# A change to a kernel

A Trainium2 kernel in raw Bass. Each change is traced through the code before it is run; then its result is given, and at the end why.

## The inputs

From the reference program:

~~~python
D_MODEL = 1024
BATCH = 1
SEQ = 1024
DEPTH = 1
N_META = 16
MIX_WIDTH = D_MODEL
MIX_A = MIX_WIDTH // 2
MIX_B = MIX_WIDTH - MIX_A
N_POOL_GROUPS = 4
POOL_GROUP_DIM = MIX_A // N_POOL_GROUPS
POOL_WINDOWS = (2, 4, 8, 16)
N_CONV_HEADS = 8
CONV_WIDTH = 3
MIX_IN = MIX_A + 3 * MIX_B
N_PEER_HEADS = 8
N_KEYS = 128
N_EXPERTS = N_KEYS * N_KEYS
D_QUERY = 256
D_QUERY_HALF = D_QUERY // 2
PEER_TOPK = 16
TOKEN_BLOCK = 128
EPS = 1e-6
kernel_name = "hymba_pool_shortconv_peer_layer"
_drawn_inputs = setup_inputs
def setup_inputs(seed: int = 0) -> dict:
    key = jax.random.key(seed)
    ks = jax.random.split(key, 16)
    f32 = jnp.float32
    nrm = lambda k, shape, scale: jax.random.normal(k, shape, f32) * scale
    gain = lambda k, shape: 1.0 + 0.02 * jax.random.normal(k, shape, f32)
    return {
        "x": jax.random.normal(ks[0], (BATCH, SEQ, D_MODEL), f32),
        "meta_tokens": nrm(ks[1], (N_META, D_MODEL), 1.0),
        "norm_mix_g": gain(ks[2], (DEPTH, D_MODEL)),
        "w_in": nrm(ks[3], (DEPTH, D_MODEL, MIX_IN), D_MODEL ** -0.5),
        "pool_w": nrm(ks[4], (DEPTH, N_POOL_GROUPS, POOL_GROUP_DIM, POOL_GROUP_DIM), POOL_GROUP_DIM ** -0.5),
        "pool_scale": 1.0 + 0.1 * jax.random.normal(ks[5], (DEPTH, MIX_A), f32),
        "conv_w": nrm(ks[6], (DEPTH, CONV_WIDTH, MIX_B), CONV_WIDTH ** -0.5),
        "norm_a_g": gain(ks[7], (DEPTH, MIX_A)),
        "norm_b_g": gain(ks[8], (DEPTH, MIX_B)),
        "w_out": nrm(ks[9], (DEPTH, MIX_WIDTH, D_MODEL), MIX_WIDTH ** -0.5),
        "norm_ffn_g": gain(ks[10], (DEPTH, D_MODEL)),
        "w_query": nrm(ks[11], (DEPTH, D_MODEL, N_PEER_HEADS * D_QUERY), D_MODEL ** -0.5),
        "sub_keys": nrm(ks[12], (DEPTH, N_PEER_HEADS, 2, N_KEYS, D_QUERY_HALF), D_QUERY_HALF ** -0.5),
        "expert_u": nrm(ks[13], (DEPTH, N_EXPERTS, D_MODEL), D_MODEL ** -0.5),
        "expert_v": nrm(ks[14], (DEPTH, N_EXPERTS, D_MODEL), 0.5),
        "norm_final_g": gain(ks[15], (D_MODEL,)),
    }
def setup_inputs(seed=0):
    import zlib
    import numpy as np
    out = dict(_drawn_inputs(seed))
    spreads = {}
    factors = {'meta_tokens': 2.734,
     'norm_a_g': 30.076,
     'norm_b_g': 31.472,
     'norm_final_g': 23.553,
     'norm_ffn_g': 16.868}
    for name, (base, spread) in spreads.items():
        noise = np.random.default_rng([zlib.crc32(name.encode()), seed]).standard_normal(out[name].shape)
        drawn = base * np.exp(spread * noise) if base else spread * noise
        out[name] = __import__('jax').numpy.asarray(drawn.astype(out[name].dtype))
    for name, factor in factors.items():
        out[name] = (out[name] * factor).astype(out[name].dtype)
    return out
~~~

## The kernel

This version passes the check below. Parts that the changes do not touch are left out, as marked.

~~~python
import concourse.bass as bass
from concourse import mybir
from concourse.alu_op_type import AluOpType as ALU
from contextlib import ExitStack
import numpy as np
FP32 = mybir.dt.float32
U32 = mybir.dt.uint32
BF16 = mybir.dt.bfloat16
ACT = mybir.ActivationFunctionType
AX = mybir.AxisListType
P = 128
D = 1024
KD = D // P
SEQ, META = 1024, 16
GW = 256
GT = GW // P
GRPS = SEQ // GW
COLS = GW + META
TILES = SEQ // P
NG = 4
HEADS, KEYS, TOPK = 8, 128, 16
HP = 2 * HEADS
HK = HEADS * TOPK
EPS = 1e-6
LOWEST = -3.0e38
BASE = (0, 256, 512, 768)
DENSE_TILES = 4
DT = DENSE_TILES * P
GATHERED = TILES - DENSE_TILES
GATHERED_RANK = {0: 0, 3: 1, 6: 2, 7: 3}
SCATTER_RANK = 1
DENSE_RANK = {2: 0, 4: 1, 5: 2}
TABLED = len(DENSE_RANK)
DENSE_PLACE = {SCATTER_RANK: 0, **{r: 1 + t for r, t in DENSE_RANK.items()}}
TILE = [BASE[r // GT] // P + r % GT for r in range(TILES)]
DENSE_TILE = [TILE[r] for r in DENSE_PLACE]
GATHERED_TILE = [TILE[r] for r in GATHERED_RANK]
DENSE_OF = [[r for r in DENSE_PLACE if r // GT == n] for n in range(GRPS)]
SUB = 2 * P
WSLOTS = 4
RING = 8
PAIRS = 4
CAND = 64
HOTS = 8
HOTBUFS = 3
BATCHES = TABLED * P // HOTS
CHUNK = 32
STAGES = 2
CHUNKS = DT // CHUNK
FIRST_CHUNK = P // CHUNK
TABLE_CHUNKS = CHUNKS - FIRST_CHUNK
ZEROED = 4
GJ = 4
HALF_GROUPS = KEYS // GJ
VJ = 8
GROUPS = KEYS // VJ
SUMS = 2 * DENSE_TILES
USLOTS = 4
GSLOTS = VJ + 2
EARLY = GSLOTS
BETWEEN = 6
ROUTES_AFTER = 3
AFTER_BATCH = [8 * x + 5 for x in range(BETWEEN)]
FILL = [[(f"conv{g}", 4.0) for g in range(4)] + [("gate", gate), ("y", y), ("outp", outp), ("query", query)]
        for gate, y, outp, query in ((0.0, 0.0, 0.0, 0.0), (4.0, 22.0, 10.0, 68.0), (4.0, 22.0, 10.0, 68.0), (0.0, 15.0, 0.0, 66.0))]
HOT_FILL = 1.0
DENSE_SPEED = 1.0
FIRST_FILL = 42.0
KEYS_ROWS = 3
def program(nc, hT, x_rows, w_all, sub_keys, pool_w, small, rows_g, expert_u, expert_v, uT, out):
    h2_d = nc.dram_tensor("h2_scratch", (TILES, P, D), FP32, kind="Internal").ap()
    xf_d = nc.dram_tensor("xf_scratch", (TILES, P, D), FP32, kind="Internal").ap()
    xfT_d = nc.dram_tensor("xfT_scratch", (P, KD, DT), FP32, kind="Internal").ap()
    g_d = nc.dram_tensor("gate_tables", (HALF_GROUPS, P, CHUNKS, GJ * CHUNK), FP32, kind="Internal").ap()
# ... lines 75 to 109 left out
    ROWS = [("u", 0), ("u", 1), ("v", 0), ("u", 2), ("v", 1), ("u", 3), ("v", 2), ("v", 3)]
    first_row = {s: HK * i for i, s in enumerate(ROWS)}
    LAST_ROW = HK * len(ROWS)
    ctx = ExitStack()
    with ctx:
        def sb(name, shape, dt=FP32):
            return ctx.enter_context(nc.sbuf_tensor(name, shape, dt))
        def sem(name):
            return ctx.enter_context(nc.semaphore(name))
        ARENA = 34528
        arena = sb("arena", [P, ARENA])
        def at(offset, *shape):
            n = int(np.prod(shape))
            assert offset + n <= ARENA, (offset, shape)
            v = arena[:, offset:offset + n]
            return v.rearrange("p (a b) -> p a b", a=shape[0]) if len(shape) == 2 else v
# ... lines 126 to 128 left out
        SQ = 12288 + 2 * KD * COLS
        sq, h2b = at(SQ, KD, COLS), at(SQ, GT, D)
        PROJ = SQ + KD * COLS
# ... lines 132 to 134 left out
        REST = PROJ + 20 * COLS + D
# ... lines 136 to 144 left out
        hots = at(12288, HOTBUFS * 2 * HOTS, KEYS).rearrange("p (c s t) j -> p c s t j", c=HOTBUFS, s=2)
        tables = at(18432, STAGES * KEYS, CHUNK).rearrange("p (c j) t -> p c j t", c=STAGES)
        routeT = at(26624, 3, TABLED * P)
# ... lines 148 to 165 left out
        ones = sb("ones", [P, P])
        iota = sb("iota", [P, KEYS])
# ... lines 168 to 191 left out
        psum = ctx.enter_context(nc.psum_tensor("pairs", [P, PAIRS, 1024], FP32))
# ... lines 193 to 236 left out
        exped = sem("exped")
        row_in = [sem(f"row_in{i}") for i in range(RING)]
        rows_used = sem("rows_used")
        gelu_done = sem("gelu_done")
        h3_ready = sem("h3_ready")
        root_done = sem("root_done")
        out_ready = sem("out_ready")
        out_kept = sem("out_kept")
        s_shifted = sem("s_shifted")
        s_exped = sem("s_exped")
        s_gates = sem("s_gates")
        zero_ready = sem("zero_ready")
        zeroed = sem("zeroed")
        scattered = sem("scattered")
        d_shifted = sem("d_shifted")
        d_exped = sem("d_exped")
        d_gates = sem("d_gates")
        turned = sem("turned")
        turned_out = sem("turned_out")
        hot_first = sem("hot_first")
        hot_gated = sem("hot_gated")
        table_full = sem("table_full")
        table_out = sem("table_out")
        table_kept = [sem(f"table_kept{i}") for i in range(STAGES)]
        first_kept = sem("first_kept")
        xfT_in = sem("xfT_in")
        u_in = [sem(f"u_in{i}") for i in range(USLOTS)]
        v_in = [sem(f"v_in{i}") for i in range(VJ)]
        g_in = [sem(f"g_in{i}") for i in range(2)]
        s_full = sem("s_full")
        act_ready = sem("act_ready")
        w_ready = sem("w_ready")
        o_full = sem("o_full")
        o_added = sem("o_added")
        d_h2_in = sem("d_h2_in")
        d_root = sem("d_root")
        d_out = sem("d_out")
        def full(step):
            return position[step] + 1
        def width(n):
            return COLS if n == 0 else GW
        def empty(step):
            return emptied_count[position[step]]
        def of_tile(d, t):
            return d[t, :, :]
        g_flat = g_d.rearrange("g p c n -> (g p c n)").unsqueeze(1)
        zeros = junk[:].rearrange("p a b -> p (a b)").bitcast(FP32)[:, 0:FIRST_CHUNK * GJ * CHUNK]
        LAST_STEP = len(steps)
        ACT_STEPS = evictor.count("act")
        COST = {"keys": 6.8, "cands": 1.4, "pairs": 6.2, "digits": 3.7, "pick": 5.4, "keep": 1.2, "spread": 1.5, "route": 1.0, "row": 1.35}
        PLACES_US = 10.0
        def ranking_of(r):
            return ([("keys", r, q) for q in range(4)] + [("cands", r, 0)] + [("pairs", r, q) for q in range(2)]
                    + [("digits", r, 0), ("pick", r, 0), ("keep", r, 0)])
        def ranking_of_two(r, keys):
            one, two = ranking_of(r), ranking_of(r + 1)
            return one[:8] + two[:keys] + one[8:] + two[keys:]
        plan, to_rank, ranked = {}, [], set()
        rows, since_digits = 0, 0.0
        def take(us):
            nonlocal rows, since_digits
            got, spent = [], 0.0
            since_digits += 100.0
            while spent < us:
                row_ready = rows < 2 * HK and list(GATHERED_RANK)[rows // HK] in ranked
                if to_rank and not (to_rank[0][0] == "pick" and since_digits < PLACES_US):
                    unit = to_rank.pop(0)
# ... lines 304 to 316 left out
        TURN_US, QUERY_US = 17.0, 14.2
        def step_at(n, where, us):
            if where == "query":
                i = int((us - TURN_US) // QUERY_US)
                return ("query", n, min(i, 3)) if i >= 0 else ("turn", n, GT - 1)
            return {"conv0": ("bcv", n, 1), "conv1": ("bcv", n, 2), "conv2": ("bcv", n, 3), "conv3": ("bcv", n, 4),
                    "gate": ("bcv", n, 5), "y": ("pool", n, 0) if n < GRPS - 1 else ("turn", n, GT - 1), "outp": ("ynorm", n, 0)}[where]
# ... lines 324 to 375 left out
        for i, (unit, c) in enumerate(zip(late, cost)):
# ... lines 377 to 383 left out
            else:
                order.append(unit)
            if held and done + 2 < len(items) and all(k == "sum" for k, _, _ in items[done:done + 3]):
                order.append(held.pop())
            if i < first_fill:
                continue
            share = (c - cost[first_fill]) / (cost[-1] - cost[first_fill])
            until = min(len(items), VJ + int((len(items) - VJ) * share * DENSE_SPEED))
            order += items[done:until]
            done = until
        order += items[done:]
        for t in reversed(range(DENSE_TILES)):
            at_item = order.index(("sum", GROUPS - 1, min(2 * t + 3, SUMS - 1)))
            order.insert(at_item + 1, ("dense_out", t, 0))
        order.append(("finish", tail, 0))
        beside = {x: [] for x in range(KEYS)}
        x, early = 0, [t for t in range(2) if first_row["u", t] + HK <= rows]
        for kind, a, b in order:
            if kind == "gate":
                x = a
            elif kind == "row" and (a + 1) % HK == 0 and ROWS[a // HK][0] == "u":
                if early is None:
                    beside[x].append(("dots", ROWS[a // HK][1]))
                else:
                    early.append(ROWS[a // HK][1])
            elif kind == "digits":
                beside[x].append(("places", a))
            elif kind == "keys" and (a, b) == (TILES - 1, 3):
                beside[x] += [("exp", 0)] + [("dots", t) for t in early]
                early = None
            elif kind == "keep" and a == TILES - 1:
                beside[x].append(("exp", 1))
            elif kind == "total":
                beside[x].append(("root", a))
            elif kind == "finish":
                beside[x].append(("store", a))
            elif kind == "sum" and a == GROUPS - 1 and b % 2 == 1:
                beside[x].append(("dense_root", b // 2))
        block = ctx.enter_context(nc.Block())
        @block.sync
        def _(sp):
            def load_x(n):
                if n >= 2:
                    sp.wait_ge(pe_step, full(("query", n - 2, 3)))
                    if DENSE_OF[n - 2]:
                        sp.wait_ge(xfT_kept[n - 2], 16 * len(DENSE_OF[n - 2]))
                sp.dma_start(xnT[n % 2][:, :, 0:GW], hT[:, :, BASE[n] + META:BASE[n] + COLS]).then_inc(xT_loaded[n], 16)
            loads = [0]
            def load_w():
                k = loads[0]
                loads[0] += 1
                if k >= WSLOTS:
                    _, by, count = uses[k - WSLOTS]
                    sp.wait_ge(pe_step if by == "step" else w_freed, count)
                sp.dma_start(wslot[k % WSLOTS].rearrange("p k n -> p (k n)"), w_all[uses[k][0], :, :]).then_inc(w_loaded[k % WSLOTS], 16)
            for s in range(2):
                sp.dma_start(xnT[0][:, s * NG:(s + 1) * NG, :], hT[:, s * NG:(s + 1) * NG, BASE[0]:BASE[0] + COLS]).then_inc(x_first[s], 16)
# ... lines 441 to 447 left out
            for n in range(GRPS):
                for i in range(20 if n + 1 < GRPS else 18):
                    load_w()
                    if i == 0 and 2 <= n + 1 < GRPS:
                        load_x(n + 1)
            sp.wait_ge(pe_step, LAST_STEP)
            for n in range(GRPS):
                if DENSE_OF[n]:
                    sp.wait_ge(xfT_kept[n], 16 * len(DENSE_OF[n]))
            sp.dma_start(xfT, xfT_d).then_inc(xfT_in, 16)
            def load_u(x):
                if x >= USLOTS:
                    sp.wait_ge(s_full, x - USLOTS + 1)
                sp.dma_start(uslot[:, x % USLOTS, :], uT[x, :, :]).then_inc(u_in[x % USLOTS], 16)
            def load_v(g, j):
                if g > 0:
                    sp.wait_ge(o_full, g * SUMS)
                x = g * VJ + j
                sp.dma_start(vrows[:, j, :], v_rows[:, x * D:(x + 1) * D]).then_inc(v_in[j], 16)
            def load_gates(h):
                if h >= 2:
                    sp.wait_ge(w_ready, GJ * (h - 2) + GJ)
                sp.dma_start(gtab[h % 2].rearrange("p c j t -> p c (j t)"), g_d[h, :, :, :]).then_inc(g_in[h % 2], 16)
            for x in range(USLOTS):
                load_u(x)
            next_u = USLOTS
            for c in range(TABLE_CHUNKS):
                while next_u - USLOTS < BETWEEN and AFTER_BATCH[next_u - USLOTS] < (c + 1) * (CHUNK // HOTS):
                    load_u(next_u)
                    next_u += 1
                sp.wait_ge(table_out, (c + 1) * (CHUNK // 4))
                to, of = g_d[:, :, FIRST_CHUNK + c, :].rearrange("g p n -> p g n"), tables[:, c % STAGES].rearrange("p (g j) t -> p g (j t)", j=GJ)
                if c < TABLE_CHUNKS - 1:
                    sp.dma_start(to, of).then_inc(table_kept[c % STAGES], 16)
                else:
                    sp.dma_start(to[:, 0:2], of[:, 0:2]).then_inc(first_kept, 16)
                    sp.dma_start(to[:, 2:], of[:, 2:]).then_inc(table_kept[c % STAGES], 16)
            sp.wait_ge(table_full, 2 * BATCHES)
            for j in range(3):
                load_v(0, j)
            def stage_kept(c):
                sp.wait_ge(table_kept[c], 16 * ((TABLE_CHUNKS - 1 - c) // STAGES + 1))
            last_stage = (TABLE_CHUNKS - 1) % STAGES
            assert last_stage == STAGES - 1
            for c in range(last_stage):
                stage_kept(c)
            sp.wait_ge(first_kept, 16)
            sp.wait_ge(scattered, 16 * HK)
            load_gates(0)
            for j in range(3, VJ):
                load_v(0, j)
            stage_kept(last_stage)
            load_gates(1)
            for t in range(DENSE_TILES):
                sp.dma_start(sums[:, t, :], of_tile(h2_d, DENSE_TILE[t])).then_inc(d_h2_in, 16)
            while next_u < EARLY + USLOTS:
                load_u(next_u)
                next_u += 1
            pending = []
            for kind, a, b in dense:
                if kind == "tile":
                    if EARLY <= a < KEYS - USLOTS:
                        load_u(a + USLOTS)
                    if pending:
                        load_v(*pending.pop(0))
                    if a % GJ == 0 and 0 < a and a // GJ + 1 < HALF_GROUPS:
                        load_gates(a // GJ + 1)
                elif b == SUMS - 1 and a + 1 < GROUPS:
                    for j in range(3):
                        load_v(a + 1, j)
                    pending = [(a + 1, j) for j in range(3, VJ)]
            for t in range(DENSE_TILES):
                sp.wait_ge(d_out, t + 1)
                sp.dma_start(of_tile(out, DENSE_TILE[t]), sums[:, t, :]).then_inc(out_kept, 16)
        @block.gpsimd
        def _(pool):
            pool.wait_ge(const_dve, 1)
            nc.gpsimd.affine_select(out=ident[:], in_=ident[:], compare_op=ALU.is_equal, fill=0.0, base=0,
                                    pattern=[[-1, P]], channel_multiplier=1).then_inc(const_pool, 1)
            nc.gpsimd.iota(iota[:], [[1, KEYS]], base=0, channel_multiplier=0,
                           allow_small_or_imprecise_dtypes=True).then_inc(const_pool, 1)
            nc.gpsimd.iota(token_u[:, 0:1], [[0, 1]], base=0, channel_multiplier=1).then_inc(const_pool, 1)
            nc.gpsimd.memset(zeros, 0.0).then_inc(zero_ready, 1)
            head_after = [rows_by[1 if h < 3 else 2] + RING - 1 for h in range(HEADS)]
            def scatter(h):
                if h == 0:
                    pool.wait_ge(zeroed, 16 * ZEROED)
                    pool.wait_ge(s_gates, 1)
                else:
                    pool.wait_ge(scattered, 16 * TOPK * h)
                for k in range(h * TOPK, (h + 1) * TOPK):
                    nc.gpsimd.indirect_dma_start(out=g_flat, out_offset=bass.IndirectOffsetOnAxis(ap=place[:, k:k + 1], axis=0),
                                                 in_=gate[:, k:k + 1], in_offset=None, compute_op=ALU.add).then_inc(scattered, 16)
            def load_xf(t):
                rank = list(GATHERED_RANK)[t]
                pool.wait_ge(kept[rank % GT], 32 * (rank // GT + 1))
                if t >= 2:
                    pool.wait_ge(rows_used, first_row["u", t - 2] + HK)
                pool.dma_start(xf[:, t % 2, :], of_tile(xf_d, GATHERED_TILE[t])).then_inc(xf_in[t % 2], 16)
            for i, (table, t) in enumerate(ROWS):
                if table == "u":
                    load_xf(t)
                    if t == 2:
                        pool.wait_ge(routed, GATHERED)
                        pool.dma_start(g_final, rows_g[:, D:2 * D]).then_inc(g_final_in, 16)
                    pool.wait_ge(routed, t + 1)
                else:
                    if t == 0:
                        pool.wait_ge(keyed, 4 * TILES)
                    else:
                        pool.wait_ge(rows_used, first_row["v", t - 1] + 1)
                    pool.dma_start(h2, of_tile(h2_d, GATHERED_TILE[t])).then_inc(h2_in, 16)
                for k in range(HK):
                    r = HK * i + k
                    if r >= RING:
                        pool.wait_ge(rows_used, r - RING + 1)
                    nc.gpsimd.indirect_dma_start(out=ring[:, r % RING, :], out_offset=None, in_=expert_u if table == "u" else expert_v,
                                                 in_offset=bass.IndirectOffsetOnAxis(ap=idx[:, t, k:k + 1], axis=0)).then_inc(row_in[r % RING], 16)
                    for h in range(HEADS):
                        if head_after[h] == r:
                            scatter(h)
        @block.tensor
        def _(pe):
            pe.wait_ge(const_dve, 2)
            pe.wait_ge(const_pool, 2)
            used = [0]
            def next_w():
                k = used[0]
                used[0] += 1
                pe.wait_ge(w_loaded[k % WSLOTS], 16 * (k // WSLOTS) + 16)
                return wslot[k % WSLOTS]
            def chunk(out_, w, c, xn):
                for k in range(KD):
                    last = nc.tensor.matmul(out_, w[:, k, c * P:(c + 1) * P], xn[:, k, :], start=(k == 0), stop=(k == KD - 1))
                return last
            for s, (kind, n, i) in enumerate(steps):
                pair = psum[:, s % PAIRS, :]
                if s >= PAIRS:
                    pe.wait_ge(emptied[evictor[s - PAIRS]], emptied_count[s - PAIRS])
                if kind == "sumsq":
                    parts = KD if n == 0 else 2
                    for k in range(parts):
                        if n == 0 and k % NG == 0:
                            pe.wait_ge(x_squared, 2 if k else 1)
                        elif n > 0 and k == 0:
                            pe.wait_ge(x_added, n)
                        last = nc.tensor.matmul(pair[:, 0:width(n)], ones[:], sq[:, k, 0:width(n)], start=(k == 0), stop=(k == parts - 1))
                elif kind == "pa":
                    if i % 2 == 0:
                        w = next_w()
                    for k in range(KD):
                        if i == 0:
                            pe.wait_ge(xn_ready, KD * n + k + 1)
                        last = nc.tensor.matmul(pair[:, 0:width(n)], w[:, k, i % 2 * P:(i % 2 + 1) * P], xnT[n % 2][:, k, 0:width(n)],
                                                start=(k == 0), stop=(k == KD - 1))
# ... lines 603 to 606 left out
                elif kind == "pool":
                    if n == 0:
                        pe.wait_ge(const_in, 48)
                    for g in range(NG):
                        pe.wait_ge(pooled, n * NG + g + 1)
                        last = nc.tensor.matmul(pair[:, g * GW:(g + 1) * GW], poolw[:, g, :], yT[:, g, :], start=True, stop=True)
                elif kind == "ynorm":
                    pe.wait_ge(y_added, n + 1)
                    for c in range(2):
                        last = nc.tensor.matmul(pair[:, c * GW:(c + 1) * GW], ones[:], sq[:, c * NG, 0:GW], start=True, stop=True)
                elif kind == "outp":
# ... lines 618 to 620 left out
                    for q in range(2):
                        for k in range(NG):
                            if t == 0 and q == 0:
                                pe.wait_ge(y_ready, KD * n + NG * half + k + 1)
                            last = nc.tensor.matmul(pair[:, q * 512:(q + 1) * 512], yT[:, NG * (1 - half) + k, t * P:(t + 1) * P],
                                                    w_out[q].rearrange("p k n -> p (k n)")[:, k * 512:(k + 1) * 512],
                                                    start=(k == 0), stop=(k == NG - 1))
                elif kind == "turn":
                    pe.wait_ge(xf_ready, n * GT + i + 1)
                    for k in range(KD):
                        last = nc.tensor.transpose(pair[:, k * P:(k + 1) * P], xfb[:, i, k * P:(k + 1) * P], ident[:])
                elif kind == "query":
                    if i == 0:
                        pe.wait_ge(act_emptied, empty(("turn", n, GT - 1)))
                    for c in range(4):
                        if c % 2 == 0:
# ... lines 637 to 640 left out
                elif kind == "route":
                    pe.wait_ge(d_gates, 1)
                    for m in range(3):
                        last = nc.tensor.transpose(pair[:, m * P:(m + 1) * P], route[:, m, 0, :], ident[:])
                elif kind == "score":
                    if i == 0:
                        pe.wait_ge(act_emptied, empty(("query", n, 3)))
                    t, m = i // 2, i % 2
                    for c in range(HEADS):
                        hp = m * HEADS + c
                        q = projb[:, hp, META + t * P:META + (t + 1) * P] if hp < 12 else abuf[n % 2][:, hp - 12, t * P:(t + 1) * P]
                        last = nc.tensor.matmul(pair[:, c * KEYS:(c + 1) * KEYS], q, skT[:, hp * KEYS:(hp + 1) * KEYS], start=True, stop=True)
                last.then_inc(pe_step, 1)
            pe.wait_ge(act_emptied, ACT_STEPS)
            def turn_routes(t):
                for m in range(3):
                    last = nc.tensor.transpose(bank[4 + t][:, m * P:(m + 1) * P], route[:, m, t, :], ident[:])
                last.then_inc(turned, 1)
            def score_tile(x):
                pe.wait_ge(u_in[x % USLOTS], 16 * (x // USLOTS) + 16)
                if x >= 4:
                    pe.wait_ge(act_ready, x - 3)
                for k in range(KD):
                    last = nc.tensor.matmul(score_bank[x], uslot[:, x % USLOTS, k * P:(k + 1) * P], xfT[:, k, :],
                                            start=(k == 0), stop=(k == KD - 1))
                last.then_inc(s_full, 1)
            for b in range(BATCHES):
                c = b % HOTBUFS
                pe.wait_ge(hot_gated, b + 1)
                if b % 2 == 1:
                    pe.wait_ge(hot_first, b // 2 + 1)
                for m in range(2):
                    if 2 * b + m >= 4:
                        pe.wait_ge(table_out, 2 * b + m - 3)
                    for q in range(4):
                        last = nc.tensor.matmul(g_bank[(2 * b + m) % 4][:, q * KEYS:(q + 1) * KEYS], hots[:, c, 0, 4 * m + q, :],
                                                hots[:, c, 1, 4 * m + q, :], start=True, stop=True)
                    last.then_inc(table_full, 1)
                if b == ROUTES_AFTER:
                    pe.wait_ge(d_gates, 2)
                    for t in range(1, TABLED):
                        turn_routes(t)
                if b in AFTER_BATCH:
                    x = AFTER_BATCH.index(b)
                    if x == 0:
                        pe.wait_ge(xfT_in, 16)
                        pe.wait_ge(turned_out, TABLED - 1)
                    score_tile(x)
            for x in range(BETWEEN, EARLY):
                score_tile(x)
            pe.wait_ge(table_out, 2 * BATCHES)
            for kind, a, n in dense:
                if kind == "tile":
                    if a >= EARLY:
                        score_tile(a)
                else:
                    g, t, half = a, n // 2, n % 2
                    if g == 0 and n == 0:
                        pe.wait_ge(act_ready, EARLY)
                    if g * SUMS + n >= 4:
                        pe.wait_ge(o_added, g * SUMS + n - 3)
                    for j in range(VJ):
                        x = g * VJ + j
                        if n == 0:
                            pe.wait_ge(v_in[j], 16 * g + 16)
                            pe.wait_ge(w_ready, x + 1)
                        last = nc.tensor.matmul(o_bank[n % 4], gated[:, x % GSLOTS, t * P:(t + 1) * P], vrows[:, j, half * 512:(half + 1) * 512],
                                                start=(j == 0), stop=(j == VJ - 1))
                    last.then_inc(o_full, 1)
        @block.scalar
        def _(act):
            act.wait_ge(const_dve, 3)
            def square_x(n):
                act.wait_ge(xT_loaded[n], 16)
                if n >= 2:
                    for t in range(GT):
                        act.wait_ge(kept[t], 32 * (n - 1))
                nc.scalar.activation(sq[:, :, 0:GW], xnT[n % 2][:, :, 0:GW], ACT.Square).then_inc(x_squared, 1)
            def load_xt(n, t):
                if t == 0:
                    act.wait_ge(conv_done, NG * n + NG)
                elif n > 0:
                    act.wait_ge(dve_emptied, empty(("outp", n - 1, GT - 1)))
                act.dma_start(xt[t], of_tile(x_rows, BASE[n] // P + t)).then_inc(xt_loaded[t], 16)
            def spread_after(step):
                if step == exp_after:
                    act.wait_ge(s_shifted, 1)
                    nc.scalar.activation(gate[:], gate[:], ACT.Exp).then_inc(s_exped, 1)
            def pick_places(r):
                act.wait_ge(digits_ready, r + 1)
                if r == 0:
                    act.wait_ge(place16_ready, 1)
                for a in range(TOPK):
                    last = nc.scalar.activation(pick_hot[:, a], digit[:].rearrange("p h s k -> p k (h s)"),
                                                ACT.Square, scale=32.0, bias=place16[:, a:a + 1])
                last.then_inc(hot_ready, 1)
            def picked_after(step):
                for r in picks_after.get(step, ()):
                    pick_places(r)
# ... lines 740 to 744 left out
            for kind, n, i in steps:
                if kind == "outp":
                    if i >= GT:
# ... lines 748 to 750 left out
                        act.drain()
                        nc.scalar.activation(col[:, 5 + t:6 + t], col[:, 1 + t:2 + t], ACT.Sqrt, bias=eps, scale=1.0 / D).then_inc(std_ready, 1)
                    spread_after((kind, n, i))
                    picked_after((kind, n, i))
                    continue
                if kind == "ynorm":
                    act.wait_ge(y_summed, n + 1)
                    nc.scalar.activation(ycol[:, 1, :], ycol[:, 0, :], ACT.Sqrt, bias=eps, scale=1.0 / (NG * P)).then_inc(y_root, 1)
                    picked_after((kind, n, i))
                    continue
# ... lines 761 to 769 left out
                if kind == "pool":
# ... lines 771 to 775 left out
                    for g in range(NG):
                        act.wait_ge(conv_done, NG * n + g + 1)
                        nc.scalar.activation(yT[:, NG + g, :], projb[:, 2 * g + 1, 0:GW], ACT.Copy, scale=g_ab[:, NG + g:NG + g + 1]).then_inc(y_ready, 1)
                act.wait_ge(pe_step, full((kind, n, i)))
                pair = psum[:, position[kind, n, i] % PAIRS, :]
                halves = pair.rearrange("p (c t) -> p c t", c=2)[:, :, 0:width(n)]
                if kind == "sumsq":
                    if n > 0:
                        act.wait_ge(xn_ready, KD * n)
                    nc.scalar.activation(std[:, 0:width(n)], pair[:, 0:width(n)], ACT.Sqrt, bias=eps, scale=1.0 / D).then_inc(act_emptied, 1)
                elif kind == "pa":
                    if n > 0 and i == 0:
# ... lines 788 to 792 left out
                elif kind == "pool":
                    for g in range(NG):
                        nc.scalar.activation(yT[:, g, :], pair[:, g * GW:(g + 1) * GW], ACT.Copy, scale=g_pool[:, g:g + 1]).then_inc(y_ready, 1)
                    for g in range(NG):
                        last = nc.scalar.activation(sq[:, g, 0:GW], pair[:, g * GW:(g + 1) * GW], ACT.Square, scale=pscale[:, g:g + 1])
# ... lines 798 to 803 left out
                elif kind == "query":
                    to = projb[:, 4 * i:4 * i + 4, META:COLS] if i < 3 else abuf[n % 2][:, :, 0:GW]
                    nc.scalar.activation(to, pair.rearrange("p (c t) -> p c t", c=4), ACT.Copy).then_inc(act_emptied, 1)
                    for rank in DENSE_OF[n] if i == 0 else ():
                        t = rank % GT
# ... lines 809 to 811 left out
                elif kind == "route":
                    nc.scalar.activation(routeT[:, :, 0:P], pair[:, 0:3 * P].rearrange("p (m k) -> p m k", m=3), ACT.Copy).then_inc(act_emptied, 1)
                elif kind == "score":
                    nc.scalar.activation(scores[i // 2][:, (i % 2) * D:(i % 2 + 1) * D], pair, ACT.Copy).then_inc(act_emptied, 1)
                spread_after((kind, n, i))
                picked_after((kind, n, i))
                if (kind, n, i) == ("query", GRPS - 1, 1):
                    act.wait_ge(d_shifted, TABLED - 1)
                    nc.scalar.activation(route[:, 2, 0:TABLED - 1, :], route[:, 2, 0:TABLED - 1, :], ACT.Exp).then_inc(d_exped, 1)
                if kind == "bcv" and n == 0 and i < ZEROED:
                    g = HALF_GROUPS // ZEROED
                    act.wait_ge(zero_ready, 1)
                    act.dma_start(g_d[i * g:(i + 1) * g, :, 0:FIRST_CHUNK, :].rearrange("g p c n -> p g (c n)"),
                                  zeros.unsqueeze(1).to_broadcast([P, g, FIRST_CHUNK * GJ * CHUNK])).then_inc(zeroed, 16)
            for n in range(GRPS):
                if DENSE_OF[n]:
                    act.wait_ge(xfT_kept[n], 16 * len(DENSE_OF[n]))
            for t in range(GT):
                act.wait_ge(kept[t], 32 * GRPS)
            def turn_out(t):
                act.wait_ge(turned, t)
                nc.scalar.activation(routeT[:, :, t * P:(t + 1) * P], bank[4 + t][:, 0:3 * P].rearrange("p (m k) -> p m k", m=3), ACT.Copy).then_inc(turned_out, 1)
            def first_hots(b):
                c = b % HOTBUFS
                if b >= HOTBUFS:
                    act.wait_ge(table_full, 2 * (b - HOTBUFS) + 2)
                for t in range(HOTS):
                    nc.scalar.activation(hots[:, c, 0, t, :], iota[:], ACT.Square, scale=-1.0, bias=routeT[:, 0, b * HOTS + t:b * HOTS + t + 1])
                act.drain()
                nc.scalar.activation(hots[:, c, 0], hots[:, c, 0], ACT.Relu, scale=-4.0, bias=ones[:, 0:1]).then_inc(hot_first, 1)
            def gelu_tile(x):
                if x >= GSLOTS:
                    act.wait_ge(o_full, SUMS * ((x - GSLOTS) // VJ + 1))
                act.wait_ge(s_full, x + 1)
                nc.scalar.activation(gated[:, x % GSLOTS, :], score_bank[x], ACT.Gelu).then_inc(act_ready, 1)
            first_hots(1)
            act.wait_ge(d_shifted, TABLED)
            nc.scalar.activation(route[:, 2, TABLED - 1, :], route[:, 2, TABLED - 1, :], ACT.Exp).then_inc(d_exped, 1)
            for b in range(BATCHES):
                if b - 1 in AFTER_BATCH:
                    gelu_tile(AFTER_BATCH.index(b - 1))
                if b % 2 == 1 and b + 2 < BATCHES:
                    first_hots(b + 2)
                for m in range(2):
                    n = 2 * b + m
                    c, q = n // (CHUNK // 4), n % (CHUNK // 4)
                    if q == 0 and c >= STAGES:
                        act.wait_ge(table_kept[c % STAGES], 16 * (c // STAGES))
                    act.wait_ge(table_full, n + 1)
                    nc.scalar.activation(tables[:, c % STAGES, :, 4 * q:4 * q + 4],
                                         g_bank[n % 4].rearrange("p (t j) -> p j t", t=4), ACT.Copy).then_inc(table_out, 1)
                if b == ROUTES_AFTER:
                    for t in range(1, TABLED):
                        turn_out(t)
                    act.drain()
            for x in range(KEYS):
                if x >= BETWEEN:
                    gelu_tile(x)
                for kind, t in beside[x]:
                    if kind == "places":
                        pick_places(t)
# ... lines 873 to 881 left out
                    elif kind == "root":
                        act.wait_ge(h3_ready, t + 1)
                        nc.scalar.activation(junk_a, accs[t][:, 0, :], ACT.Square, accum_out=col[:, 9:10])
                        act.drain()
                        nc.scalar.activation(col[:, 10:11], col[:, 9:10], ACT.Sqrt, bias=eps, scale=1.0 / D).then_inc(root_done, 1)
                    elif kind == "store":
                        act.wait_ge(out_ready, t + 1)
                        act.dma_start(of_tile(out, GATHERED_TILE[t]), accs[t][:, 1, :]).then_inc(out_kept, 16)
                    elif kind == "dense_root":
                        act.wait_ge(o_added, SUMS * (GROUPS - 1) + 2 * t + 2)
                        nc.scalar.activation(junk_a, sums[:, t, :], ACT.Square, accum_out=col[:, 1 + t:2 + t])
                        act.drain()
                        nc.scalar.activation(col[:, 5 + t:6 + t], col[:, 1 + t:2 + t], ACT.Sqrt, bias=eps, scale=1.0 / D).then_inc(d_root, 1)
            act.wait_ge(out_kept, 16 * TILES)
        @block.vector
        def _(dve):
            nc.vector.memset(ident[:], 1.0).then_inc(const_dve, 1)
            nc.vector.memset(ones[:], 1.0).then_inc(const_dve, 1)
            nc.vector.memset(eps, EPS).then_inc(const_dve, 1)
            def act_has(kind, n, i):
                dve.wait_ge(act_emptied, empty((kind, n, i)))
# ... lines 903 to 922 left out
            def candidates(r):
                sums_of = cand[:].rearrange("p (h c) -> p h c", c=CAND)
                both = tops_of[r][:].rearrange("p (h s) k -> p h s k", s=2)
                one, two = both[:, :, 0, :], both[:, :, 1, :]
                for start, a, na, nb in ((0, 0, 1, 16), (16, 1, 3, 8), (40, 4, 4, 4), (56, 8, 8, 1)):
                    shape = [P, HEADS, na, nb]
                    nc.vector.tensor_tensor(sums_of[:, :, start:start + na * nb].rearrange("p h (a b) -> p h a b", a=na),
                                            one[:, :, a:a + na].unsqueeze(3).to_broadcast(shape),
                                            two[:, :, 0:nb].unsqueeze(2).to_broadcast(shape), ALU.add)
                dve.drain()
# ... lines 933 to 972 left out
            def pick(r):
                dve.wait_ge(hot_ready, r + 1)
                nc.vector.tensor_tensor(pick_hot, topf[:].unsqueeze(2).to_broadcast([P, TOPK, TOPK, HP]), pick_hot, ALU.subtract)
                dve.drain()
                n = TOPK // 2
                while n > 1:
                    nc.vector.tensor_tensor(pick_hot[:, 0:n], pick_hot[:, 0:n], pick_hot[:, n:2 * n], ALU.max)
                    dve.drain()
                    n //= 2
                one, two = (pick_hot[:, a].rearrange("p k (h s) -> p k h s", s=2) for a in range(2))
                nc.vector.tensor_tensor(half_i[:].rearrange("p s (h k) -> p k h s", h=HEADS), one, two, ALU.max)
                dve.drain()
# ... lines 985 to 1010 left out
            def gathered_row(r):
                (table, t), k, slot = ROWS[r // HK], r % HK, r % RING
                row = ring[:, slot, :]
                dve.wait_ge(row_in[slot], 16 * (r // RING) + 16)
                if r >= 2:
                    dve.wait_ge(rows_used, r - 1)
# ... lines 1017 to 1029 left out
                if k == 1:
                    nc.vector.tensor_scalar(to[:, 1, :], row, weight[:, 1:2], None, ALU.mult).then_inc(rows_used, 1)
                else:
                    nc.vector.scalar_tensor_tensor(out=to[:, k % 2, :], in0=row, scalar=weight[:, k:k + 1], in1=h2 if k == 0 else to[:, k % 2, :],
                                                   op0=ALU.mult, op1=ALU.add).then_inc(rows_used, 1)
            def normalise(e, groups):
                nc.vector.tensor_reduce(gsum[:, 0, 0:groups], e, AX.X, ALU.add)
                dve.drain()
                nc.vector.reciprocal(gsum[:, 1, 0:groups], gsum[:, 0, 0:groups])
                dve.drain()
                return nc.vector.tensor_tensor(e, e, gsum[:, 1, 0:groups].unsqueeze(2).to_broadcast([P, groups, TOPK]), ALU.mult)
# ... lines 1041 to 1098 left out
            def fill(n, where):
                for u in plan[n, where]:
                    unit(*u)
            def norm_x(n):
                act_has("sumsq", n, 0)
                r = std[:, 0:width(n)]
                nc.vector.reciprocal(r, r)
                dve.drain()
                for k in range(KD):
                    x = xnT[n % 2][:, k, 0:width(n)]
                    nc.vector.scalar_tensor_tensor(out=x, in0=x, scalar=g_mix[:, k:k + 1],
                                                   in1=r, op0=ALU.mult, op1=ALU.mult).then_inc(xn_ready, 1)
# ... lines 1111 to 1140 left out
            def add_x(n):
                dve.wait_ge(x_squared, n + 2)
                nc.vector.tensor_tensor(sq[:, 0:4, 0:GW], sq[:, 0:4, 0:GW], sq[:, 4:8, 0:GW], ALU.add)
                dve.drain()
                nc.vector.tensor_tensor(sq[:, 0:2, 0:GW], sq[:, 0:2, 0:GW], sq[:, 2:4, 0:GW], ALU.add).then_inc(x_added, 1)
            def conv_gate(n, g):
                act_has("bcv", n, 4 + g // 2)
                v = projb[:, 2 * g + 1, 0:GW]
                nc.vector.tensor_tensor(v, v, projb[:, 8 + g, META:COLS], ALU.mult).then_inc(conv_done, 1)
            def add_y(n):
                dve.wait_ge(squares, n + 1)
                s = sq.rearrange("p (c k) t -> p c k t", c=2)[:, :, :, 0:GW]
                for c in range(2):
                    nc.vector.tensor_tensor(s[:, c, 0:2], s[:, c, 0:2], s[:, c, 2:4], ALU.add)
                dve.drain()
                nc.vector.tensor_tensor(s[:, :, 0], s[:, :, 0], s[:, :, 1], ALU.add).then_inc(y_added, 1)
            def roots_y(n):
                step = ("ynorm", n, 0)
                pair = psum[:, position[step] % PAIRS, :]
                dve.wait_ge(pe_step, full(step))
                for i in range(2 * GT):
                    over = tA[:, 0:2 * P] if i < GT else tB[:, 0:2 * P]
                    last = nc.vector.tensor_tensor_reduce(out=over[:, i % GT * P:(i % GT + 1) * P], in0=pair[:, i * P:(i + 1) * P], in1=ident[:],
                                                          scale=1.0, scalar=0.0, op0=ALU.mult, op1=ALU.add, accum_out=ycol[:, 0, i:i + 1])
                last.then_inc(y_summed, 1)
# ... lines 1166 to 1179 left out
            def norm_h(n, t):
                dve.wait_ge(std_ready, GT * n + t + 1)
                nc.vector.reciprocal(col[:, 11 + t:12 + t], col[:, 5 + t:6 + t])
                dve.drain()
                if n > 0:
                    dve.wait_ge(kept[t], 32 * n)
                    dve.wait_ge(pe_step, full(("turn", n - 1, t)))
                nc.vector.scalar_tensor_tensor(out=xfb[:, t, :], in0=h2b[:, t, :], scalar=col[:, 11 + t:12 + t],
                                               in1=g_ffn, op0=ALU.mult, op1=ALU.mult).then_inc(xf_ready, 1)
# ... lines 1189 to 1191 left out
            dve.wait_ge(const_pool, 2)
            nc.vector.tensor_scalar(place16[:], iota[:, 0:TOPK], -32.0, None, ALU.mult).then_inc(place16_ready, 1)
            dve.wait_ge(const_pool, 3)
            nc.vector.tensor_scalar(token_u[:, 1:2], token_u[:, 0:1], 5, None, ALU.logical_shift_right)
# ... lines 1196 to 1227 left out
            for b in range(BATCHES):
                c = b % HOTBUFS
                if b == 0:
                    act_has("route", GRPS - 1, 0)
                    dve.wait_ge(pe_step, full(("query", GRPS - 2, 3)))
                    for n in range(GRPS):
                        if DENSE_OF[n]:
                            dve.wait_ge(xfT_kept[n], 16 * len(DENSE_OF[n]))
                elif b == 1:
                    dve.wait_ge(pe_step, full(("query", GRPS - 1, 3)))
                elif b == 2:
                    dve.wait_ge(act_emptied, ACT_STEPS)
                    for t in range(GT):
                        dve.wait_ge(kept[t], 32 * GRPS)
                elif b % (P // HOTS) == 0:
                    dve.wait_ge(turned_out, b // (P // HOTS))
                if b >= HOTBUFS:
                    dve.wait_ge(table_full, 2 * (b - HOTBUFS) + 2)
                if b % 2 == 0:
                    nc.vector.tensor_tensor(hots[:, c, 0], iota[:].unsqueeze(1).to_broadcast([P, HOTS, KEYS]),
                                            routeT[:, 0, b * HOTS:(b + 1) * HOTS].unsqueeze(2).to_broadcast([P, HOTS, KEYS]), ALU.is_equal)
                for t in range(HOTS):
                    k = b * HOTS + t
                    last = nc.vector.tensor_scalar(hots[:, c, 1, t, :], iota[:], routeT[:, 1, k:k + 1], routeT[:, 2, k:k + 1], ALU.is_equal, ALU.mult)
                last.then_inc(hot_gated, 1)
                if b == ROUTES_AFTER - 1:
                    dve.wait_ge(d_exped, 2)
                    normalise(route[:, 2, 1:TABLED, :].rearrange("p t (h k) -> p (t h) k", h=HEADS), (TABLED - 1) * HEADS).then_inc(d_gates, 1)
                fill("hots", b)
            for u in order:
                unit(*u)
def kernel(x, meta_tokens, norm_mix_g, w_in, pool_w, pool_scale, conv_w, norm_a_g, norm_b_g, w_out, norm_ffn_g,
           w_query, sub_keys, expert_u, expert_v, norm_final_g):
    import concourse.bacc as bacc
    from concourse.bass_utils import run_bass_kernel_spmd
    a = lambda v: np.asarray(v)
    tiles_first = lambda w: np.ascontiguousarray(w.reshape(KD, P, -1).transpose(1, 0, 2))
# ... lines 1265 to 1268 left out
    small = np.concatenate([per_partition(a(norm_mix_g)[0]), per_partition(a(pool_scale)[0]),
                            per_partition(a(conv_w)[0].reshape(-1)), per_partition(a(norm_a_g)[0]),
                            per_partition(a(norm_b_g)[0])], axis=1)
    rows_g = np.concatenate([a(norm_ffn_g)[0], a(norm_final_g)])[None, :].repeat(P, axis=0)
    chunks = [0, 1, 2, 3, 8, 12, 9, 13, 10, 14, 11, 15, 4, 5, 6, 7]
    w_in_by_use = a(w_in)[0].reshape(D, 16, P)[:, chunks, :].reshape(D, 16 * P)
    halves = tiles_first(a(w_out)[0]).reshape(P, 2, NG, 2, 512)[:, ::-1]
    w_out_pieces = halves.transpose(1, 3, 0, 2, 4).reshape(4, P, KD * SUB)
    arrays = {
        "hT": tiles_first(h.T),
        "x": x2.reshape(TILES, P, D),
        "w_all": np.concatenate([pieces(w_in_by_use), w_out_pieces, pieces(a(w_query)[0])], axis=0),
        "sub_keys": a(sub_keys)[0].transpose(3, 0, 1, 2).reshape(P, HP * KEYS),
        "pool_w": a(pool_w)[0].transpose(1, 0, 2).reshape(P, NG * P),
        "small": small,
# ... lines 1284 to 1290 left out
    args = [nc.dram_tensor(n, v.shape, mybir.dt.from_np(v.dtype), kind="ExternalInput").ap() for n, v in arrays.items()]
    result = nc.dram_tensor("out", (TILES, P, D), FP32, kind="ExternalOutput").ap()
# ... lines 1293 to 1296 left out
~~~

## The check

Each version is built for the chip and then run in the instruction-level simulator with its race detector on. The run must end, and the outputs must be finite and agree with the reference within bounds. A version can fail by a data race, a semaphore race, a deadlock, NaN or inf, wrong values, a read of memory that it has not written, or a refusal by the build. The simulator fills memory that was never written with NaN and refuses most reads of bytes that still belong to an earlier tile.

## Change 1, to the kernel above

~~~diff
--- before.py
+++ after.py
@@ -253,7 +253,8 @@
         d_gates = sem("d_gates")
         turned = sem("turned")
         turned_out = sem("turned_out")
-        hot_first = sem("hot_first")
+        hot_act = sem("hot_act")
+        hot_pool = sem("hot_pool")
         hot_gated = sem("hot_gated")
         table_full = sem("table_full")
         table_out = sem("table_out")
@@ -419,6 +420,12 @@
                 beside[x].append(("store", a))
             elif kind == "sum" and a == GROUPS - 1 and b % 2 == 1:
                 beside[x].append(("dense_root", b // 2))
+        BY_ACT = [b for b in range(BATCHES) if b == 1 or b % 4 == 2]
+        BY_POOL = [b for b in range(BATCHES) if b % 2 == 1 and b > 1]
+        rows_then = [rows + sum(len(plan["hots", c]) for c in range(b + 1)) - sum(len(plan["hots", c]) for c in range(BATCHES)) for b in range(BATCHES)]
+        hots_before = {}
+        for b in BY_POOL:
+            hots_before.setdefault(rows_then[b - 3] + RING, []).append(b)
         block = ctx.enter_context(nc.Block())
         @block.sync
         def _(sp):
@@ -481,7 +488,8 @@
                     sp.dma_start(to, of).then_inc(table_kept[c % STAGES], 16)
                 else:
                     sp.dma_start(to[:, 0:2], of[:, 0:2]).then_inc(first_kept, 16)
-                    sp.dma_start(to[:, 2:], of[:, 2:]).then_inc(table_kept[c % STAGES], 16)
+                    sp.dma_start(to[:, 2:HALF_GROUPS // 2], of[:, 2:HALF_GROUPS // 2]).then_inc(first_kept, 16)
+                    sp.dma_start(to[:, HALF_GROUPS // 2:], of[:, HALF_GROUPS // 2:]).then_inc(table_kept[c % STAGES], 16)
             sp.wait_ge(table_full, 2 * BATCHES)
             for j in range(3):
                 load_v(0, j)
@@ -496,8 +504,9 @@
             load_gates(0)
             for j in range(3, VJ):
                 load_v(0, j)
+            sp.wait_ge(first_kept, 32)
+            load_gates(1)
             stage_kept(last_stage)
-            load_gates(1)
             for t in range(DENSE_TILES):
                 sp.dma_start(sums[:, t, :], of_tile(h2_d, DENSE_TILE[t])).then_inc(d_h2_in, 16)
             while next_u < EARLY + USLOTS:
@@ -544,6 +553,13 @@
                 if t >= 2:
                     pool.wait_ge(rows_used, first_row["u", t - 2] + HK)
                 pool.dma_start(xf[:, t % 2, :], of_tile(xf_d, GATHERED_TILE[t])).then_inc(xf_in[t % 2], 16)
+            def first_hots(b):
+                c = b % HOTBUFS
+                pool.wait_ge(table_full, 2 * (b - HOTBUFS) + 2)
+                if b // (P // HOTS) > 0:
+                    pool.wait_ge(turned_out, b // (P // HOTS))
+                nc.gpsimd.tensor_tensor(hots[:, c, 0], iota[:].unsqueeze(1).to_broadcast([P, HOTS, KEYS]),
+                                        routeT[:, 0, b * HOTS:(b + 1) * HOTS].unsqueeze(2).to_broadcast([P, HOTS, KEYS]), ALU.is_equal).then_inc(hot_pool, 1)
             for i, (table, t) in enumerate(ROWS):
                 if table == "u":
                     load_xf(t)
@@ -559,6 +575,8 @@
                     pool.dma_start(h2, of_tile(h2_d, GATHERED_TILE[t])).then_inc(h2_in, 16)
                 for k in range(HK):
                     r = HK * i + k
+                    for b in hots_before.get(r, ()):
+                        first_hots(b)
                     if r >= RING:
                         pool.wait_ge(rows_used, r - RING + 1)
                     nc.gpsimd.indirect_dma_start(out=ring[:, r % RING, :], out_offset=None, in_=expert_u if table == "u" else expert_v,
@@ -667,8 +685,10 @@
             for b in range(BATCHES):
                 c = b % HOTBUFS
                 pe.wait_ge(hot_gated, b + 1)
-                if b % 2 == 1:
-                    pe.wait_ge(hot_first, b // 2 + 1)
+                if b in BY_ACT:
+                    pe.wait_ge(hot_act, BY_ACT.index(b) + 1)
+                elif b in BY_POOL:
+                    pe.wait_ge(hot_pool, BY_POOL.index(b) + 1)
                 for m in range(2):
                     if 2 * b + m >= 4:
                         pe.wait_ge(table_out, 2 * b + m - 3)
@@ -838,7 +858,7 @@
                 for t in range(HOTS):
                     nc.scalar.activation(hots[:, c, 0, t, :], iota[:], ACT.Square, scale=-1.0, bias=routeT[:, 0, b * HOTS + t:b * HOTS + t + 1])
                 act.drain()
-                nc.scalar.activation(hots[:, c, 0], hots[:, c, 0], ACT.Relu, scale=-4.0, bias=ones[:, 0:1]).then_inc(hot_first, 1)
+                nc.scalar.activation(hots[:, c, 0], hots[:, c, 0], ACT.Relu, scale=-4.0, bias=ones[:, 0:1]).then_inc(hot_act, 1)
             def gelu_tile(x):
                 if x >= GSLOTS:
                     act.wait_ge(o_full, SUMS * ((x - GSLOTS) // VJ + 1))
@@ -850,8 +870,8 @@
             for b in range(BATCHES):
                 if b - 1 in AFTER_BATCH:
                     gelu_tile(AFTER_BATCH.index(b - 1))
-                if b % 2 == 1 and b + 2 < BATCHES:
-                    first_hots(b + 2)
+                if b + 1 in BY_ACT:
+                    first_hots(b + 1)
                 for m in range(2):
                     n = 2 * b + m
                     c, q = n // (CHUNK // 4), n % (CHUNK // 4)
@@ -1243,7 +1263,7 @@
                     dve.wait_ge(turned_out, b // (P // HOTS))
                 if b >= HOTBUFS:
                     dve.wait_ge(table_full, 2 * (b - HOTBUFS) + 2)
-                if b % 2 == 0:
+                if b % 4 == 0:
                     nc.vector.tensor_tensor(hots[:, c, 0], iota[:].unsqueeze(1).to_broadcast([P, HOTS, KEYS]),
                                             routeT[:, 0, b * HOTS:(b + 1) * HOTS].unsqueeze(2).to_broadcast([P, HOTS, KEYS]), ALU.is_equal)
                 for t in range(HOTS):
~~~

### Trace

1. Hunks in order.
- Semaphores: `hot_first` is replaced by `hot_act` and `hot_pool`.
- Build-time lists: `BY_ACT`, `BY_POOL`, `rows_then` and `hots_before` appear.
- SP, last chunk: the store splits into three. Groups 0:2 and 2:16 both increment `first_kept`; groups 16:32 increment `table_kept[1]`.
- SP, later: `load_gates(1)` moves ahead of `stage_kept(last_stage)`, behind `first_kept` 32.
- Pool: a new `first_hots(b)` writes `hots[:, c, 0]` and reads `iota` and `routeT[:, 0]`. It is called inside the row loop.
- PE: each batch in `BY_ACT` or `BY_POOL` waits for `hot_act` or `hot_pool` by list index.
- ACT: `first_hots` increments `hot_act`, and the loop calls it when `b + 1 in BY_ACT`.
- DVE: the first half is made only for `b % 4 == 0`.

2. Lists. `BATCHES` = 3·128/8 = 48. `BY_ACT` = 1, 2, 6, 10, ..., 46, which is 13 entries. `BY_POOL` = 3, 5, ..., 47, which is 23. DVE takes 0, 4, ..., 44, which is 12. The sum is 48, so every batch has exactly one intended owner. Batch b uses slot b % 3.

3. SP store split. Does the first `sp.wait_ge(first_kept, 16)` name one store? Two stores on the SP queue, groups 0:2 and 2:16, each add 16 to `first_kept`. Both are issued before any wait on it. The Trainium skill's DMA page says that the engines of a DMA finish independently, that completion on one issuing engine is not FIFO, and that two DMAs in flight sharing one semaphore let a wait pass before the earlier one has fully landed. The value 16 can therefore be reached by increments of both stores, and `load_gates(0)` then reads `g_d[0]`, which belongs to the first store. That is a semaphore race at the end of the table phase. Its place in the ranking is left to the last step.

4. The moved `load_gates(1)`. It reads group 1, in the 0:2 piece, after `first_kept` 32, the full total. Groups from 16 up are loaded later, after `stage_kept(1)`, which waits 16·((12-1-1)//2+1) = 96. Stage 1 gets six increments, for c = 1, 3, 5, 7, 9, 11, so that total is complete. The moved line is ordered.

5. Pool's `first_hots`. For b = 3, c = 0, it waits `table_full` 2, so PE has finished batch 0 in slot 0. For b = 5, c = 2, it waits `table_full` 6, after batch 2. For b = 47, c = 2, it waits `table_full` 90 and `turned_out` 47//16 = 2. The value 2 is exactly what `turn_out(1)` and `turn_out(2)` give. Batches 3 to 15 read `routeT` tile 0. ACT's "route" copy wrote it, DVE awaited that copy at batch 0, and the chain through `hot_gated`, PE and `table_full` carries it. `iota` was written by Pool itself, at start; PE waits `const_pool` 2 before its first step, and `table_full` carries that back to Pool. Operands are SBUF fp32, so the PSUM ban does not apply. Against PE's reads of the slot and the writers of `iota` and `routeT`, these accesses are ordered.

6. Can Pool's placement block rows that DVE needs first? The key for b is `rows_then[b - 3] + RING`. Row r-1 of Pool needs `rows_used` ≥ r - RING = `rows_then[b - 3]`, the count after DVE's fill of batch b-3. Pool then waits for PE's batch b-3, and that batch needs no later row. The code of `take` is partly left out, so whether every unit in `plan["hots", c]` is a row cannot be read. No printed line makes a cycle.

7. ACT's calls. Before the loop stands, untouched by the diff:
`first_hots(1)`
`act.wait_ge(d_shifted, TABLED)`
The old loop began its calls with `if b % 2 == 1 and b + 2 < BATCHES`, so at b = 1 it made batch 3; batch 1 was made only ahead of the loop. The new condition is `if b + 1 in BY_ACT: first_hots(b + 1)`. At b = 0, b + 1 = 1, and 1 is in `BY_ACT`. Is batch 1 then made twice? The hunks at 838 and 850 both shift by 20, so nothing between them was removed. It is made twice.

8. Counts on `hot_act`. Before the loop: 1, for batch 1. At ACT b = 0: 2, for batch 1 again. At b = 1: 3, for batch 2. At b = 5: 4, for batch 6. At b = 45: 14, for batch 46. PE waits `BY_ACT.index(b) + 1`: batch 1 needs 1, batch 2 needs 2, batch 6 needs 3, batch 46 needs 13. From batch 2 on, every wait is met by the previous production.

9. Batch 1. PE waits `hot_gated` 2 and `hot_act` 1. For 2b + m = 2 and 3 there is no `table_out` wait. It then reads `hots[:, 1, 0]`. The second `first_hots(1)` skips its only slot wait, since `if b >= HOTBUFS` is false for 1. Its eight Square activations overwrite the finished one-hots with squared distances, then drain, then Relu. Is there another edge? ACT passes `d_shifted` 3 and the Exp beforehand, and neither waits for nor signals PE's batch 1. DVE's `hot_gated` 2 waits only on query step 3 of the last group. So PE's read and ACT's second write are unordered.

10. Batch 2. PE waits `hot_gated` 3 and `hot_act` 2, the latter coming from the duplicate of batch 1. For m = 0 it also waits `table_out` 1, signalled in ACT's b = 0. ACT writes slot 2 in `first_hots(2)` at the head of its b = 1 trip, after `table_out` 2. PE's m = 0 matmuls read `hots[:, 2, 0, 0:4]` with only `table_out` 1 and `hot_act` 2 behind them, so the read is not ordered after the write. For m = 1, `table_out` 2 still precedes the call in program order.

11. Does it heal? Batch 6, m = 0: PE waits `table_out` 9, given in ACT's b = 4, while `first_hots(6)` runs at b = 5 after `table_out` 10. `hot_act` 3 came from batch 2. Slot 0 still holds batch 3's half. It is the same unordered pair, and it repeats through batch 46.

12. DVE's change. Batches 0, 4, ..., 44 keep, from 4 on, the wait on `table_full` 2(b-3)+2 and increment `hot_gated` after their last operation, so batch 4 in slot 1 follows PE's batch 1. Against PE's reads DVE's part is sound.

13. Weighing. Two faults stand. The doubled `first_hots(1)` leaves ACT writes to `hots` and PE reads of the same bytes unordered from batches 1 and 2 onwards, on every schedule. The shared `first_kept` count is met only after the last chunk. Wrong gate tables would follow in the values, but the race in SBUF comes first. The forecast is a data race on `hots` between ACT and PE.

Verdict before the run: it fails with a data race (chance of passing: 3 in 100).

### Result

The version was refused by the build.

~~~text
AssertionError: tensor_tensor on nc.gpsimd: is_equal with in0 dt.float32, in1 dt.float32 and out dt.float32 has no Pool-engine datapath: with a floating-point out the Pool engine runs only pow, or add, subtract and mult on floating-point inputs (neuron-cc: NCC_IBIR766 "the Pool engine only supports pow/add/subtract/mult for float TensorTensor", or NCC_IXCG966 / NCC_IXCG083 when in0 is a 32- or 64-bit integer); use nc.vector.tensor_tensor
  line 1313, in kernel: program(nc, *args, result)
  line 531, in program: @block.gpsimd
  line 579, in _: first_hots(b)
  line 561, in first_hots: nc.gpsimd.tensor_tensor(hots[:, c, 0], iota[:].unsqueeze(1).to_broadcast([P, HOTS, KEYS]),
~~~

## Trying a fix

The message refuses `is_equal` with two fp32 inputs and an fp32 output in a Pool `tensor_tensor`; with a floating-point output that form runs only pow, add, subtract and mult. The line is the one in Pool's `first_hots`, which the change took over from DVE. Step 5 checked only memory and order there. The repair has to give `hots[:, c, 0]` the same ones and zeros, still on Pool: eight `tensor_scalar` compares of `iota` with one `routeT` column each, with `hot_pool` raised by the last. No other printed Pool `tensor_tensor` compares. Two slips that the build hid, steps 7 and 3, are mended too: ACT makes batch 1 ahead of its loop and again at b = 0, and `first_kept` 16 can mix two stores of 16 each, so the wait becomes 32.

~~~diff
--- before.py
+++ after.py
@@ -500,10 +500,9 @@
             for c in range(last_stage):
                 stage_kept(c)
-            sp.wait_ge(first_kept, 16)
+            sp.wait_ge(first_kept, 32)
             sp.wait_ge(scattered, 16 * HK)
             load_gates(0)
             for j in range(3, VJ):
                 load_v(0, j)
-            sp.wait_ge(first_kept, 32)
             load_gates(1)
             stage_kept(last_stage)
@@ -559,6 +558,8 @@
                 if b // (P // HOTS) > 0:
                     pool.wait_ge(turned_out, b // (P // HOTS))
-                nc.gpsimd.tensor_tensor(hots[:, c, 0], iota[:].unsqueeze(1).to_broadcast([P, HOTS, KEYS]),
-                                        routeT[:, 0, b * HOTS:(b + 1) * HOTS].unsqueeze(2).to_broadcast([P, HOTS, KEYS]), ALU.is_equal).then_inc(hot_pool, 1)
+                for t in range(HOTS):
+                    k = b * HOTS + t
+                    last = nc.gpsimd.tensor_scalar(hots[:, c, 0, t, :], iota[:], routeT[:, 0, k:k + 1], None, ALU.is_equal)
+                last.then_inc(hot_pool, 1)
             for i, (table, t) in enumerate(ROWS):
                 if table == "u":
@@ -871,5 +872,5 @@
                 if b - 1 in AFTER_BATCH:
                     gelu_tile(AFTER_BATCH.index(b - 1))
-                if b + 1 in BY_ACT:
+                if b > 0 and b + 1 in BY_ACT:
                     first_hots(b + 1)
                 for m in range(2):
~~~

The compares no longer use the refused form, and each of `hot_act` 1 to 13 now names its own batch. Both pieces that add to `first_kept` have landed before any gate table is loaded. New risks are that Pool refuses the compare in `tensor_scalar` as well, that the left-out place of `gtab[1]` overlaps `tables` still being stored, and that `rows_then` miscounts if the hot fills hold other units than rows. A pass is likelier than not. Chance of passing: 66 in 100.

The patched version passed the check.

The run confirms that Pool builds this compare as `tensor_scalar` and that the whole patch passes in the simulator; the patched version was not run on a chip. It cures the refusal and keeps the odd batches from 3 on with Pool. The `first_kept` and batch 1 hunks were not tested alone. The place of `gtab[1]` and the units in the hot fills stand in left-out lines, so on those two risks only the run speaks. The wait for 32 holds `load_gates(0)` for groups 2:16, which it does not read; a semaphore of its own for that store would leave it out of this wait.

## Why change 1 failed

The rule comes from the message: on `nc.gpsimd`, a `tensor_tensor` with a floating-point out takes a short list of arithmetic operators, and comparisons are not among them. The assertion is raised while `program` traces the Pool block, so none of the failing version's orderings were run.

Before the change the even batches made this comparison on `nc.vector.tensor_tensor`, the builder to which the message sends it, and the odd ones were made by ACT with Square and Relu.

The trace in hindsight. Step 5 stopped short. It closed legality with "Operands are SBUF fp32, so the PSUM ban does not apply" after tracing the ordering. Memory and dtype were looked at; whether Pool offers `ALU.is_equal` for `tensor_tensor` was assumed. The printed signs were DVE's `tensor_tensor` comparison written again on `nc.gpsimd`, a float out, and a comparison as the operator.

Step 13 ranked a race first, but a refusal while tracing comes before any run.

The two faults that the trace named recount correctly, but no run showed them. The patched version has neither: `if b > 0 and b + 1 in BY_ACT` leaves batch 1 to the call ahead of the loop (steps 7 to 11), and `first_kept` is awaited at its full total of 32 before `load_gates(0)` (step 3).

To carry over. When a change moves an elementwise instruction from the Vector engine to Pool, check the pair of instruction and ALU operator against what Pool accepts for that dtype, and do so before tracing semaphores, because a refusal by the build precedes any race.
